# A change to a kernel

A Trainium2 kernel in raw Bass. Each change is traced through the code before it is run; then its result is given, and at the end why.

## The inputs

From the reference program:

~~~python
D_MODEL = 1024
BATCH = 1
SEQ = 256
DEPTH = 1
N_HEADS = 8
QK_NOPE_DIM = 64
QK_ROPE_DIM = 32
V_HEAD_DIM = 64
Q_LORA_RANK = 256
KV_LORA_RANK = 256
ROPE_THETA = 10000.0
ATTN_WIDTH = N_HEADS * V_HEAD_DIM
Q_BLOCK = 128
FOURIER_GROUPS = 8
FOURIER_GROUP_DIM = 64
FOURIER_WIDTH = FOURIER_GROUPS * FOURIER_GROUP_DIM
N_BRANCHES = 2
N_EXPERT_GROUPS = 4
EXPERTS_PER_GROUP = 8
N_EXPERTS = N_EXPERT_GROUPS * EXPERTS_PER_GROUP
TOP_K_INNER = 2
D_EXPERT = 256
N_ADA = 6
EPS = 1e-6
IN_SIZES = (Q_LORA_RANK, KV_LORA_RANK, QK_ROPE_DIM, FOURIER_WIDTH, N_BRANCHES * D_MODEL)
IN_SPLITS = tuple(int(v) for v in np.cumsum(IN_SIZES)[:-1])
IN_COLS = int(sum(IN_SIZES))
DEPTH_2 = 2
GRID_W = 64
CTX_LEN = 256
HEAD_DIM = 64
NA_HEADS = D_MODEL // 2 // HEAD_DIM
NA_WIN_ROWS = 8
NA_WIN_COLS = 16
DIFF_HEAD_DIM = 64
DIFF_V_DIM = 2 * DIFF_HEAD_DIM
DIFF_HEADS = D_MODEL // 2 // DIFF_V_DIM
NA_WIDTH = NA_HEADS * HEAD_DIM
DIFF_QK_WIDTH = DIFF_HEADS * 2 * DIFF_HEAD_DIM
N_MOD = 9
def setup_inputs(seed=0):
    out = dict(first_inputs(seed))
    for name, value in second_inputs(seed + 1).items():
        if name != "x":
            out[name + "_2"] = value
    return out
def setup_inputs(seed=0):
    import zlib
    import numpy as np
    out = dict(_drawn_inputs(seed))
    spreads = {}
    factors = {'g_norm_mix': 8.0,
     'g_q_lat': 8.0,
     'g_kv_lat': 8.0,
     'b_gates': 8.0,
     'g_norm_ffn': 2.821,
     'b_router_group': 6.133,
     'b_router_expert': 8.0,
     'na_rpb_2': 6.134}
    for name, (base, spread) in spreads.items():
        noise = np.random.default_rng([zlib.crc32(name.encode()), seed]).standard_normal(out[name].shape)
        drawn = base * np.exp(spread * noise) if base else spread * noise
        out[name] = __import__('jax').numpy.asarray(drawn.astype(out[name].dtype))
    for name, factor in factors.items():
        out[name] = (out[name] * factor).astype(out[name].dtype)
    return out
~~~

## The kernel

This version passes the check below. Parts that the changes do not touch are left out, as marked.

~~~python
import concourse.bass as bass
from concourse import mybir
from contextlib import ExitStack
import numpy as np
P = 128
D = 1024
KD = D // P
S = 256
TB = S // P
EPS = 1e-6
H1, NOPE, ROPE, VD = 8, 64, 32, 64
QKD = NOPE + ROPE
# ... lines 13 to 15 left out
NEXP = NG * NE8
FU = 256
D_FF = 2816
FF_UNITS = D_FF // FU
# ... lines 20 to 25 left out
SLOTS = 3
UNIT_PAGES = 3
MSLOTS = 2
ADA, FIN, MOD0, MOD1 = 0, 48, 64, 136
NMOD = 208
_o = 0
VCOL = {}
# ... lines 33 to 45 left out
NPAGES = _n
MOD_AT, _n = {}, 0
for _name, _c in (("first", 8), ("gates", 13), ("moe", NEXP), ("ctx_ff", FF_UNITS), ("ff00", FF_UNITS),
                  ("mixer", 1), ("ff01", FF_UNITS), ("ff10", FF_UNITS), ("cin", 6)):
    MOD_AT[_name] = _n
# ... lines 51 to 53 left out
MOE_ADA = (FIN + 16) // 2 - MOD_AT["moe"]
MOE_CTX = MOE_ADA + 10
assert 2 * (MOD_AT["moe"] + MOE_CTX - 1) >= MOD0 + 16
def build(nc, pages, mpages, acts, vecs, mbias, small):
# ... lines 58 to 60 left out
    with ctx:
        def sb(name, shape, dt=f32):
            return ctx.enter_context(nc.sbuf_tensor(name, shape, dt))
        sems = {}
        def sem(name):
            if name not in sems:
                sems[name] = ctx.enter_context(nc.semaphore(name))
            return sems[name]
# ... lines 69 to 73 left out
        HT = sb("HT", [P, KD, S])
        CT = sb("CT", [P, KD, S])
        YH = sb("YH", [P, KD, S], f32r)
        YL = sb("YL", [P, KD, S], f32r)
        YCH = sb("YCH", [P, KD, S], f32r)
        YCL = sb("YCL", [P, KD, S], f32r)
        XR = sb("XR", [P, KD, S])
        RT = sb("RT", [P, 2 * S])
        NA_ = sb("NA_", [P, KD])
        HG = sb("HG", [P, KD])
        MODT = sb("MODT", [P, NMOD, 2])
        MB = sb("MB", [P, NMOD, 2])
        V = sb("V", [P, NVEC])
# ... lines 87 to 93 stand in the diff
        HL = sb("HL", [P, 2, S], f32r)
        IDENT = sb("IDENT", [P, P])
        ROTB = sb("ROTB", [P, P])
# ... lines 97 to 150 left out
        PS = [ctx.enter_context(nc.psum_tensor(f"bank{b}", [P, 512], f32)) for b in range(8)]
        ACC, GU, MODB, MISC = (0, 1, 2, 3), (4, 5), 6, 7
# ... lines 153 to 156 left out
        s_page = sem("page_used")
        s_macc = sem("mod_summed")
        s_modp = sem("mod_product")
        s_tile = sem("tile_done")
        s_fa = sem("act_read_tile")
        s_fd = sem("dve_read_tile")
        s_modev = sem("mod_taken")
        s_hid = sem("hid_done")
        s_hx = sem("hid_step")
        s_mx = sem("mod_step")
        s_mk, s_msk = sem("mask_product"), sem("mask_copied")
        s_silu = sem("silu_done")
        s_sq = sem("norm_squares")
        s_rt, s_ri, s_xr, s_yf, s_y = (sem("norm_root"), sem("norm_coef"), sem("norm_scaled"), sem("norm_result"),
                                         sem("norm_split"))
        s_ac, s_dc = sem("act_chain"), sem("dve_chain")
        tiles, order = {}, []
        freed = {"act": 0, "dve": 0}
        done = [0]
        def tile(name, n, banks, reader, page=None, own=None, free=None):
            for i in range(n):
                ends = page(i) if callable(page) else None if page is None else page + i
                if own is not None:
                    ready = own
                elif ends is None:
                    done[0] += 1
                    ready = (s_tile, done[0])
                else:
                    ready = (s_page, ends + 1)
                if free is not None:
                    rel = free(i)
                else:
                    freed[reader] += 1
                    rel = ({"act": s_fa, "dve": s_fd}[reader], freed[reader])
                b = banks[i % len(banks)]
                tiles[name, i] = (b, ready, rel)
                order.append((name, i))
        PA = PAGE_AT
# ... lines 195 to 222 left out
        tile("wout", 4, (0, 1), "dve", PA["wout"])
        tile("ss1", 1, (MISC,), "act")
        tile("rt", 1, (0,), "dve")
# ... lines 226 to 232 stand in the diff
        sums("acc_00", PA["ff00"] + FF_UNITS * UNIT_PAGES - 1)
        tile("kac0", 1, (4,), "act")
        tile("ss6", 1, (MISC,), "act")
# ... lines 236 to 266 left out
        tile("aout", 4, (2, 3), "dve", PA["aout"])
        tile("ss7", 1, (MISC,), "act")
        sums("acc_01", PA["ff01"] + FF_UNITS * UNIT_PAGES - 1)
        tile("ss8", 1, (MISC,), "act")
# ... lines 271 to 276 left out
        tile("cout", 4, (0, 1), "dve", PA["cout"])
# ... lines 278 to 280 left out
        prev_free, last = {}, {}
# ... lines 282 to 285 left out
        def bank(name, i=0):
            return PS[tiles[name, i][0]]
        def opened(pe, name, i=0):
            if prev_free[name, i] is not None:
                pe.wait_ge(*prev_free[name, i])
            return bank(name, i)
        def filled(eng, name, i=0):
            eng.wait_ge(*tiles[name, i][1])
            return bank(name, i)
        OPERANDS = {"y": (YH, YL), "yc": (YCH, YCL)}
        NORMS = [
# ... lines 297 to 304 left out
            (HT, "y", "norm_g", 24, MOD1 + 8, MOD1, 0),
            (HT, "y", "norm_g", 32, MOD1 + 32, MOD1 + 24, 0),
            (HT, "y", "norm_g", 40, MOD1 + 56, MOD1 + 48, 0),
# ... lines 308 to 324 stand in the diff
            u = 0
            for j, (n, vectors) in enumerate(parts):
# ... lines 327 to 333 stand in the diff
                if n % 2:
                    unit(u + n - 1, 0, vectors)
                if j < len(between):
# ... lines 337 to 340 left out
        def _(sp):
            def page(p, i=0):
                if p >= SLOTS:
                    sp.wait_ge(s_lo, i * 2 * UNIT_PAGES + (p + 1 - SLOTS))
                sp.dma_start(raw[:, p % SLOTS, :], pages[i * 2 * UNIT_PAGES + p]).then_inc(slot[p % SLOTS], 16)
# ... lines 346 to 382 left out
        def _(pool):
            def rest(p, i=0):
                pool.wait_ge(s_hi, i * SLOTS + (p + 1))
                nc.gpsimd.tensor_tensor(WL[:, p % SLOTS, :], raw[:, p % SLOTS, :], WH[:, p % SLOTS, :].bitcast(f32),
                                        ALU.subtract).then_inc(s_lo, 1)
# ... lines 388 to 393 left out
        def _(pe):
            mm = nc.tensor.matmul
# ... lines 396 to 403 left out
            def arrived(p, i=0):
                pe.wait_ge(s_lo, i * 2 * UNIT_PAGES + (p + 1))
                return WH[:, p % SLOTS, :], WL[:, p % SLOTS, :]
            def shaped(pair, pattern, **sizes):
                return [x.rearrange(pattern, **sizes) for x in pair]
            def mod_product(m, i=0, nv=1):
                pe.wait_ge(s_macc, i * 2 + (m + 1))
                if m:
                    pe.wait_ge(s_modev, i * 2 + m)
                for b in range(2):
                    for vi in range(nv):
# ... lines 415 to 435 stand in the diff
                if inc:
                    last.then_inc(s_page, 1)
                return last
            Y, YC = (YH, YL), (YCH, YCL)
# ... lines 440 to 449 stand in the diff
                        pe.wait_ge(*rel)
                def unit(u, i, vectors):
                    p, U = p0 + UNIT_PAGES * u, u0 + u
                    if routed:
                        pe.wait_ge(sem("cmask"), i * 2 + (u + 1))
                        pe.wait_ge(s_modev, i * 2 + (MOD_AT[name] + u - 1))
                        mm(PS[MODB][:, 0:S], ONES[0:NEXP, :], CMASK[:, u % 2, :], start=True, stop=True,
                           skip_group_check=True).then_inc(s_mk, 1)
# ... lines 458 to 466 stand in the diff
                        last.then_inc(s_page, 1)
# ... lines 468 to 493 stand in the diff
                last_read.clear()
                for b in range(8):
                    last_read[b] = None
# ... lines 497 to 502 left out
            for m in range(MOD_AT["gates"]):
                mod_product(m)
            norm(0)
# ... lines 506 to 512 stand in the diff
            last.then_inc(s_tile, 1)
            for q in range(2):
                linear(PA["win_f"] + q, opened(pe, "f", q), Y)
# ... lines 516 to 520 left out
            last.then_inc(s_tile, 1)
# ... lines 522 to 528 left out
            for t in range(4):
# ... lines 530 to 534 left out
                last.then_inc(s_tile if t < 3 else s_page, 1)
# ... lines 536 to 539 left out
            for t in range(2):
# ... lines 541 to 545 left out
                last.then_inc(s_tile if t < 1 else s_page, 1)
# ... lines 547 to 549 left out
            for t in range(TB):
# ... lines 551 to 554 left out
                last.then_inc(s_tile if t < TB - 1 else s_page, 1)
            mod_product(m)
            m += 1
            pe.wait_ge(s_fa, tiles["qh3", 0][2][1])
# ... lines 559 to 573 left out
            def turn1(h):
# ... lines 575 to 580 left out
                last.then_inc(s_tile, 1)
# ... lines 582 to 599 left out
            pe.wait_ge(s_fd, tiles["f", 1][2][1])
            for t in range(4):
# ... lines 602 to 606 left out
                last.then_inc(s_tile, 1)
            pe.wait_ge(s_fd, tiles["fd", 3][2][1])
            for t in range(2):
# ... lines 610 to 615 left out
                last.then_inc(s_tile, 1)
            for t, (nm, x) in enumerate((("bra", [a[:, 0:4, :] for a in Y]), ("brf", [a[:, 4:8, :] for a in Y]))):
# ... lines 618 to 621 left out
                for q in range(4):
                    ps = opened(pe, nm, q)
                    linear(PA["br"] + 2 * t + q // 2, ps, x, k_tiles=4, wcol=512, off=(q % 2) * S, inc=(q % 2 == 1))
            for q in range(4):
# ... lines 626 to 633 stand in the diff
                    last = mm(ps[:, t * 64:t * 64 + NG + NEXP], XR[:, k, t * P:(t + 1) * P], WRT[:, k, :],
                              start=(k == 0), stop=(k == KD - 1))
            last.then_inc(s_tile, 1)
            ps = opened(pe, "ct")
            pe.wait_ge(sem("comb"), 1)
            for t in range(TB):
                last = nc.tensor.transpose(ps[0:NEXP, t * P:(t + 1) * P], RW[:, 7, t * NEXP:(t + 1) * NEXP], IDENT[:])
            last.then_inc(s_tile, 1)
            def context_norm():
# ... lines 643 to 658 stand in the diff
                linear(PA["proj_a"] + q, opened(pe, "kax", q), Y, ready=(lambda k: y_ready(6, k)) if q == 0 else None)
            def keys(nm, base):
# ... lines 661 to 663 left out
            def values(nm, base):
                for q in range(2):
# ... lines 666 to 672 left out
                    last.then_inc(s_page, 1)
# ... lines 674 to 676 left out
            def turn2(name, semn, a, src):
# ... lines 678 to 681 left out
                last.then_inc(s_tile, 1)
            for a in range(NA_N + 1):
                if a < NA_N:
                    h, qb = a // TB, a % TB
                    o = HD * (h % 2)
                    if a == 0:
                        pe.wait_ge(s_fa, tiles["qa", 1][2][1])
                        pe.wait_ge(s_fd, tiles["va1", 1][2][1])
                    ps = opened(pe, f"sa{a}")
                    mm(ps[:, :], QA[o:o + HD, h // 2, qb * P:(qb + 1) * P], KA[o:o + HD, h // 2, :],
                       start=True, stop=True).then_inc(s_tile, 1)
# ... lines 693 to 711 left out
            pe.wait_ge(s_fa, tiles["kb1", 1][2][1])
            pe.wait_ge(sem("in_mid"), 16 * N_MID)
            for t in range(4):
# ... lines 715 to 718 left out
                last.then_inc(s_tile, 1)
            for a in range(DF_N + 1):
                if a < DF_N:
# ... lines 722 to 724 left out
                    for mp in range(2):
                        o = HD * mp
                        ps = opened(pe, f"sd{2 * a + mp}")
                        mm(ps[:, :], QA[o:o + HD, h, qb * P:(qb + 1) * P], KA[o:o + HD, h, :],
                           start=True, stop=True).then_inc(s_tile, 1)
                if a >= 1:
# ... lines 731 to 733 left out
                    if qb == 1:
# ... lines 735 to 739 left out
                        last.then_inc(s_tile, 1)
            for t in range(2):
                ps = opened(pe, "sssub", t)
                pe.wait_ge(sem("sub_sq"), t + 1)
                mm(ps[:, :], ONES[:], XR[:, 2 * t:2 * t + 2, :].rearrange("p a t -> p (a t)"),
                   start=True, stop=True).then_inc(s_tile, 1)
            for q in range(4):
                ps = opened(pe, "aout", q)
# ... lines 748 to 760 stand in the diff
                linear(PA["cin"] + 8 + q, opened(pe, "cb", q), Y)
                if q < 3:
                    mod_product(MOD_AT["cin"] + 3 + q)
            for q in range(4):
# ... lines 765 to 773 stand in the diff
            chain = [0]
            def link(ins):
                chain[0] += 1
                ins.then_inc(s_ac, 1)
                act.wait_ge(s_ac, chain[0])
# ... lines 779 to 809 stand in the diff
                    act.wait_ge(s_page, i * 2 * UNIT_PAGES + (p + 1 - SLOTS))
                act.wait_ge(slot[p % SLOTS], i * (2 * UNIT_PAGES // SLOTS * 16) + 16 * (p // SLOTS + 1))
                f(WH[:, p % SLOTS, :], raw[:, p % SLOTS, :], ACT.Copy).then_inc(s_hi, 1)
            at = [0]
            def after(p):
                while at[0] <= min(p + SLOTS, NPAGES - 1):
                    split(at[0])
                    at[0] += 1
            def ff_pass(name, between=()):
                p0, u0, n, src, routed, acc, parts = PASSES[name]
                assert at[0] == p0 + SLOTS
                def unit(u, i, vectors):
                    p = p0 + UNIT_PAGES * u
                    if routed:
                        act.wait_ge(s_mk, i * 2 + (u + 1))
                        if u or not isinstance(i, int):
                            act.wait_ge(s_hid, i * 4 + (2 * (u0 + u) + 2))
                        f(MSK[:], PS[MODB][:, 0:S], ACT.Copy).then_inc(s_msk, 1)
                    for j in range(2):
                        act.wait_ge(s_page, i * 2 * UNIT_PAGES + (p + j + 1))
# ... lines 830 to 839 stand in the diff
                act.dma_start(dst, src).then_inc(sem(s_in), 16)
            act.wait_ge(sem("in_vecs"), 16)
            f(CA[:].rearrange("p k v -> p v k"), V[:, VCOL["c"]:VCOL["c"] + 24].rearrange("p (v k) -> p v k", v=3),
              ACT.Silu).then_inc(sem("silu_c"), 1)
            for dst, src, s_in in ((POSI, small["pos"].partition_broadcast(QKD), "in_small"),
# ... lines 845 to 852 left out
                act.dma_start(dst, src).then_inc(sem(s_in), 16)
# ... lines 854 to 862 left out
            free(f(QL[:, KL:2 * KL, :], ps[:, :].rearrange("p (a t) -> p a t", a=2), ACT.Copy), "kv")
            after(PA["win_kv"])
# ... lines 865 to 871 stand in the diff
            after(PA["win_f"])
            after(PA["win_f"] + 1)
# ... lines 874 to 877 left out
            for q in range(8):
                ps = filled(act, "g", q)
                for b in range(2):
                    j = 2 * q + b
                    last = f(G[:, j, :], ps[:, b * S:(b + 1) * S], ACT.Sigmoid,
                             bias=V[:, VCOL["b_gates"] + j:VCOL["b_gates"] + j + 1])
                free(last, "g", q)
                after(PA["win_g"] + q)
            for t in range(4):
                ps = filled(act, f"qh{t}")
                free(f(QK[:, 2 * t:2 * t + 2, :], ps[0:QKD, :].rearrange("p (a t) -> p a t", a=2), ACT.Copy,
                       scale=float(QKD) ** -0.5), f"qh{t}")
# ... lines 890 to 898 left out
            def copy1(h):
                ps = filled(act, f"pt{h}")
                f(PT1[:, h % 2, :, :], ps[:, :].rearrange("p (a t) -> p a t", a=2), ACT.Copy).then_inc(sem("pt1"), 1)
            for h in range(H1 + 1):
                if h < H1:
                    exp1(h)
                if h >= 1:
# ... lines 906 to 918 stand in the diff
            act.wait_ge(sem("rt_d2"), 1)
            f(RW[:, 1, 8:10], RW[:, 1, 8:10], ACT.Exp).then_inc(sem("rt_exp"), 1)
            act.wait_ge(sem("comb"), 1)
            act.dma_start(CT[:], acts[1]).then_inc(sem("in_ctx"), 16)
# ... lines 923 to 935 stand in the diff
            def two(ps):
                return ps[:, :].rearrange("p (a t) -> p a t", a=2)
# ... lines 938 to 985 left out
            for t in range(2):
                act.wait_ge(s_fd, tiles[f"od{2 * t + 1}", 0][2][1])
                if t == 0:
                    act.wait_ge(sem("na_split"), 1)
                f(XR[:, 2 * t:2 * t + 2, :], MG[:, 2 * t:2 * t + 2, :], ACT.Square).then_inc(sem("sub_sq"), 1)
            for t in range(2):
                ps = filled(act, "sssub", t)
# ... lines 993 to 1017 stand in the diff
            chain = [0]
            def link(ins):
# ... lines 1020 to 1022 left out
            def free(ins, name, i=0):
                assert tiles[name, i][2][0] == s_fd
                ins.then_inc(s_fd, 1)
# ... lines 1026 to 1029 left out
            def mod_sum(m, vectors, i=0):
                w = mraw[:, m % 2, :].rearrange("p (k n) -> p k n", k=KD)
                dve.wait_ge(mslot[m % 2], i * 16 + 16 * (m // 2 + 1))
                if m:
                    dve.wait_ge(s_macc, i * 2 + m)
                for k in range(KD):
                    if k:
                        dve.wait_ge(s_mx, i * 2 * (KD - 1) + ((KD - 1) * m + k))
                    for slot_v, vi in enumerate(vectors):
                        part, c = PS[MISC][:, slot_v * FU:(slot_v + 1) * FU], CA[:, k, vi:vi + 1]
                        out = MACC[:, m % 2, slot_v, :] if k == KD - 1 else part
                        if k == 0:
                            last = v.tensor_scalar(out, w[:, k, :], c, None, ALU.mult)
                        else:
                            last = v.scalar_tensor_tensor(out=out, in0=w[:, k, :], scalar=c, in1=part,
                                                          op0=ALU.mult, op1=ALU.add)
                    last.then_inc(s_mx if k < KD - 1 else s_macc, 1)
            def mod_take(m, i=0, nv=1):
# ... lines 1048 to 1050 left out
                v.tensor_tensor(cols(MODT), PS[MODB][:, S:S + 4].rearrange("p (b v) -> p b v", v=2)[:, :, 0:nv], cols(MB),
                                ALU.add).then_inc(s_modev, 1)
            def mod_step(m, vectors=(1,), i=0):
                mod_sum(m, vectors, i)
                mod_take(m - 1, i, len(vectors))
# ... lines 1056 to 1062 stand in the diff
                    v.scalar_tensor_tensor(out=NA_[:], in0=MODT[:, sc:sc + KD, vi], scalar=1.0,
                                           in1=vec(gname, goff, KD), op0=ALU.add, op1=ALU.mult)\
                        .then_inc(sem("norm_gain"), 1)
                dve.wait_ge(sem("norm_gain"), n + 1)
# ... lines 1067 to 1080 stand in the diff
            def residual(name, coef):
                dst, col = coef
                for q in range(4):
# ... lines 1084 to 1094 left out
            def ff_pass(name, between=()):
                p0, u0, n, src, routed, acc, parts = PASSES[name]
                steps = 3 if routed else 2
                hx0 = hx[0]
                def mask(u, e):
                    v.tensor_scalar(CMASK[:, u % 2, :], COMBT, IDENT[0:NEXP, bass.ds(e, 1)], None, ALU.mult)\
                        .then_inc(sem("cmask"), 1)
                if routed:
                    mask(0, 0)
                def unit(u, i, vectors):
                    U = u0 + u
                    for j in range(2):
                        done = [hx0 + steps * (2 * u + j)]
                        def step(ins):
                            done[0] += 1
                            ins.then_inc(s_hx, 1)
                            dve.wait_ge(s_hx, i * 4 * steps + done[0])
                        dve.wait_ge(s_silu, i * 4 + (2 * U + j + 1))
                        sil, hid = SIL[:, j, :], PS[GU[j]][:, S:2 * S]
                        step(v.tensor_tensor(hid, hid, sil, ALU.mult))
                        if routed:
                            if j == 0:
                                dve.wait_ge(s_msk, i * 2 + (u + 1))
                            step(v.tensor_tensor(hid, hid, MSK[:], ALU.mult))
                        step(v.tensor_copy(HH[:, j, :], hid))
                        v.tensor_tensor(HL[:, j, :], hid, HH[:, j, :].bitcast(f32), ALU.subtract).then_inc(s_hid, 1)
                    if routed:
# ... lines 1122 to 1133 stand in the diff
            v.memset(ONES[:], 1.0).then_inc(sem("ones"), 1)
            dve.wait_ge(sem("ones"), 1)
            dve.wait_ge(sem("in_mb"), 16)
# ... lines 1137 to 1142 left out
            dve.wait_ge(s_modev, MOD_AT["gates"])
# ... lines 1144 to 1147 left out
            v.tensor_reduce(LAMT[:, 0:2], LAMV[:, 0:4:2, :], AX.X, ALU.add).then_inc(sem("lam_dot"), 1)
# ... lines 1149 to 1172 left out
            dve.wait_ge(*tiles["sslat", 0][2])
            link(v.reciprocal(RT[:], RT[:]))
            for half in range(2):
# ... lines 1176 to 1181 left out
                split(QL[:, k, :], OPERANDS["yc"], k).then_inc(sem("lat_n"), 1)
# ... lines 1183 to 1254 left out
                split(G[:, k, :], OPERANDS["yc"], k).then_inc(sem("merged"), 1)
# ... lines 1256 to 1304 left out
            v.tensor_tensor(RW[:, 1, 8:10], m2, m1, ALU.subtract).then_inc(sem("rt_d2"), 1)
# ... lines 1306 to 1317 left out
            for t in range(TB):
                cw = RW[:, 7, t * NEXP:(t + 1) * NEXP].rearrange("p (g e) -> p g e", g=NG)
                last = v.tensor_tensor(cw, oh[:, t, :].unsqueeze(2).broadcast_to([P, NG, NE8]),
                                       oh1[:, t:t + 1, :].broadcast_to([P, NG, NE8]), ALU.mult)
                if t == 0:
                    link(last)
# ... lines 1324 to 1335 stand in the diff
            for q in range(2):
                for c in range(2):
                    ps = filled(dve, f"va{q}", c)
# ... lines 1339 to 1369 left out
            for t in range(4):
# ... lines 1371 to 1376 left out
                dve.wait_ge(*tiles["rotb", t][2])
            v.memset(ST[:, 31:32], 0.0).then_inc(sem("rope2"), 1)
            split(XR[:, 0:4, :], OPERANDS["y"], slice(0, 4)).then_inc(sem("na_split"), 1)
# ... lines 1380 to 1401 left out
            dve.wait_ge(*tiles["od3", 0][2])
            mod_sum(MOD_AT["mixer"], (1,))
            for t in range(2):
                dve.wait_ge(*tiles["sssub", t][2])
# ... lines 1406 to 1409 left out
                split(MG[:, k, :], OPERANDS["y"], slice(4 + 2 * t, 6 + 2 * t)).then_inc(sem("sub_norm"), 1)
            residual("aout", (HT, modcol(MOD0 + 40)))
            norm(7)
# ... lines 1413 to 1421 stand in the diff
                ps = filled(dve, f"ch{q}")
                dve.wait_ge(*tiles[f"cg{q}", 0][2])
                free(v.tensor_tensor(UU[:, 2 * q:2 * q + 2, 1:S + 1], two(ps), CG[:, 2 * q:2 * q + 2, :], ALU.mult), f"ch{q}")
                mod_step(MOD_AT["cin"] + q)
            dve.wait_ge(*tiles["ch3", 0][2])
# ... lines 1427 to 1435 left out
            for q in range(4):
# ... lines 1437 to 1439 left out
                dve.wait_ge(*tiles["cb", q][2])
                split(BV[:, k, :], OPERANDS["yc"], k).then_inc(sem("bv_done"), 1)
# ... lines 1442 to 1461 left out
def kernel(**inputs):
# ... lines 1463 to 1466 left out
    def put(name, x, at=0, width=PAGE):
# ... lines 1468 to 1485 left out
    moe = np.concatenate([_ff_pages(a["w_expert_gate"][0, e], a["w_expert_up"][0, e], a["w_expert_down"][0, e])
# ... lines 1487 to 1499 left out
    bg, cg, hh = (_page_k(a["conv_w_in_2"][0][:, i * D:(i + 1) * D]) for i in range(3))
# ... lines 1501 to 1533 left out
    norm = 1.0 / np.sqrt(S * 64.0)
# ... lines 1535 to 1565 left out
~~~

## The check

Each version is built for the chip and then run in the instruction-level simulator with its race detector on. The run must end, and the outputs must be finite and agree with the reference within bounds. A version can fail by a data race, a semaphore race, a deadlock, NaN or inf, wrong values, a read of memory that it has not written, or a refusal by the build. The simulator fills memory that was never written with NaN and refuses most reads of bytes that still belong to an earlier tile.

## Change 1, to the kernel above

~~~diff
--- before.py
+++ after.py
@@ -87,7 +87,6 @@
         CA = sb("CA", [P, KD, 3])
         EPSC = sb("EPSC", [P, 1])
         ONES = sb("ONES", [P, P])
-        ZW = sb("ZW", [P, P], bf16)
         SIL = sb("SIL", [P, 2, S])
         MSK = sb("MSK", [P, S])
         HH = sb("HH", [P, 2, S], f32r)
@@ -226,7 +225,7 @@
         tile("ct", 1, (1,), "dve")
         tile("ss2", 1, (MODB,), "act")
         sums("acc_moe", PA["moe"] + NEXP * UNIT_PAGES - 1)
-        tile("ss3", 1, (MISC,), "act")
+        tile("ss3", 1, (MODB,), "act")
         tile("ss4", 1, (MODB,), "act")
         sums("acc_ctx", PA["ctx_ff"] + FF_UNITS * UNIT_PAGES - 1)
         tile("ss5", 1, (MODB,), "act")
@@ -308,17 +307,20 @@
             (HT, None, "g_fin2", 0, None, None, 0),
         ]
         NCH = 4
+        PLAIN = (0, 1)
+        TAIL = {"ff01": 8, "ff10": 9, "ff11": 11}
         SPLITS = [sum(1 for x in NORMS[:n] if x[1] in OPERANDS) for n in range(len(NORMS) + 1)]
         N_SMALL, N_MID = 12, 4
-        MID_NORM = {"ctx_ff": "ss4", "ff00": "ss5"}
+        MID_NORM = {"ctx_ff": ((1, "ss3"), (3, "ss4")), "ff00": ((2, "ss5"),), "ff01": (), "ff10": ()}
         PASSES, _u = {}, 0
         for name, n, src, routed, acc, parts in (
-                ("moe", NEXP, "y", True, "acc_moe", ((MOE_ADA, (0,)), (MOE_CTX - MOE_ADA, (1, 2)), (NEXP - MOE_CTX, (1, 2)))),
-                ("ctx_ff", FF_UNITS, "yc", False, "acc_ctx", ((2, (1,)), (FF_UNITS - 2, (1,)))),
-                ("ff00", FF_UNITS, "y", False, "acc_00", ((2, (1,)), (FF_UNITS - 2, (1,)))),
-                ("ff01", FF_UNITS, "y", False, "acc_01", ((FF_UNITS, (1,)),)),
-                ("ff10", FF_UNITS, "y", False, "acc_10", ((FF_UNITS, (1,)),)),
-                ("ff11", FF_UNITS, "y", False, "acc_11", ((FF_UNITS, ()),))):
+                ("moe", NEXP, "y", True, "acc_moe", ((1, (0,)), (MOE_ADA - 1, (0,)), (MOE_CTX - MOE_ADA, (1, 2)),
+                                                     (NEXP - MOE_CTX, (1, 2)))),
+                ("ctx_ff", FF_UNITS, "yc", False, "acc_ctx", ((1, (1,)), (2, (1,)), (FF_UNITS - 4, (1,)), (1, (1,)))),
+                ("ff00", FF_UNITS, "y", False, "acc_00", ((1, (1,)), (1, (1,)), (FF_UNITS - 2, (1,)))),
+                ("ff01", FF_UNITS, "y", False, "acc_01", ((2, (1,)), (FF_UNITS - 2, (1,)))),
+                ("ff10", FF_UNITS, "y", False, "acc_10", ((2, (1,)), (FF_UNITS - 2, (1,)))),
+                ("ff11", FF_UNITS, "y", False, "acc_11", ((2, ()), (FF_UNITS - 2, ())))):
             PASSES[name] = (PA[name], _u, n, src, routed, acc, parts)
             _u += n
         def units(eng, parts, unit, between=()):
@@ -327,7 +329,7 @@
                 if n == 2:
                     unit(u, 0, vectors)
                     unit(u + 1, 0, vectors)
-                else:
+                elif n > 2:
                     with eng.Fori(0, n // 2) as i:
                         unit(u, i, vectors)
                         unit(u + 1, i, vectors)
@@ -415,21 +417,36 @@
                         last = mm(PS[MODB][:, S + 2 * b + vi:S + 2 * b + vi + 1], MACC[:, m % 2, vi, b * P:(b + 1) * P],
                                   ONES[:, 0:1], start=True, stop=True, skip_group_check=True)
                 last.then_inc(s_modp, 1)
+            def norm_chunk(n, c):
+                ps = opened(pe, f"ss{n}") if c == 0 else bank(f"ss{n}")
+                pe.wait_ge(s_sq, NCH * n + c + 1)
+                for k in (2 * c, 2 * c + 1):
+                    last = mm(ps[:, 0:S], ONES[:], XR[:, k, :], start=(k == 0), stop=(k == KD - 1), skip_group_check=True)
+                if c == NCH - 1:
+                    last.then_inc(s_tile, 1)
             def norm(n):
-                ps = opened(pe, f"ss{n}")
+                for c in range(NCH):
+                    norm_chunk(n, c)
+            def y_ready(n, k=KD - 1):
+                pe.wait_ge(s_y, KD * SPLITS[n] + k + 1)
+            def first_page(n, ps, x, w):
                 for k in range(KD):
-                    if k % 2 == 0:
-                        pe.wait_ge(s_sq, NCH * n + k // 2 + 1)
-                    last = mm(ps[:, 0:S], ONES[:], XR[:, k, :], start=(k == 0), stop=(k == KD - 1))
-                last.then_inc(s_tile, 1)
-            def y_ready(n, k=KD - 1):
-                pe.wait_ge(s_y, NCH * SPLITS[n] + k // 2 + 1)
+                    pe.wait_ge(s_yf, KD * n + k + 1)
+                    for h in range(2):
+                        o = ps[:, h * S:(h + 1) * S]
+                        mm(o, w(0, k, h), x[0][:, k, :], start=(k == 0 and h == 0), stop=False, skip_group_check=True)
+                        mm(o, w(1, k, h), x[0][:, k, :], start=False, stop=False, skip_group_check=True)
+                    y_ready(n, k)
+                    for h in range(2):
+                        last = mm(ps[:, h * S:(h + 1) * S], w(0, k, h), x[1][:, k, :], start=False, stop=(k == KD - 1),
+                                  skip_group_check=True)
+                return last
             def linear(p, ps, x, ready=None, k_tiles=KD, wcol=FU, off=0, inc=True):
                 w = shaped([a[:, 0:k_tiles * wcol] for a in arrived(p)], "p (k n) -> p k n", k=k_tiles)
                 for b in range(2):
                     c = off + b * P
                     for k in range(k_tiles):
-                        if ready is not None and b == 0 and k % 2 == 0:
+                        if ready is not None and b == 0:
                             ready(k)
                         last = mm3(ps[:, b * S:(b + 1) * S], [a[:, k, c:c + P] for a in w], [a[:, k, :] for a in x],
                                    k == 0, k == k_tiles - 1)
@@ -440,10 +457,8 @@
             def ff_pass(name, norm_of, between=()):
                 p0, u0, n, src, routed, acc, parts = PASSES[name]
                 x = OPERANDS[src]
+                tail = TAIL[name] if name in TAIL else None
                 before(acc)
-                for b in range(4):
-                    ps = opened(pe, acc, b)
-                    mm(ps[:, :], ZW[:], ZW[:, 0:1].broadcast_to([P, 512]), start=True, stop=True, skip_group_check=True)
                 for b in GU:
                     rel = last_read[b]
                     if rel is not None:
@@ -458,9 +473,12 @@
                     for j in range(2):
                         w = shaped(arrived(p + j, i), "p (k g n) -> p k g n", k=KD, g=2)
                         pe.wait_ge(s_hid, i * 4 + (2 * U + j + 1))
+                        if u == 0 and j == 0 and norm_of not in PLAIN:
+                            first_page(norm_of, PS[GU[j]], x, lambda a, k, g: w[a][:, k, g, :]).then_inc(s_page, 1)
+                            continue
                         for g in range(2):
                             for k in range(KD):
-                                if u == 0 and j == 0 and g == 0 and k % 2 == 0:
+                                if u == 0 and j == 0 and g == 0:
                                     y_ready(norm_of, k)
                                 last = mm3(PS[GU[j]][:, g * S:(g + 1) * S], [a[:, k, g, :] for a in w],
                                            [a[:, k, :] for a in x], k == 0, k == KD - 1)
@@ -468,26 +486,27 @@
                     if vectors:
                         if routed:
                             pe.wait_ge(s_msk, i * 2 + (u + 1))
-                        elif u >= 2 and name in MID_NORM:
-                            pe.wait_ge(*tiles[MID_NORM[name], 0][2])
+                        else:
+                            for at_unit, ss in MID_NORM[name]:
+                                if u >= at_unit:
+                                    pe.wait_ge(*tiles[ss, 0][2])
                         mod_product(MOD_AT[name] + u - 1, i, len(vectors))
                     w = shaped(arrived(p + 2, i), "p (j n) -> p j n", j=2)
                     def down(b, j):
+                        if u == 0 and j == 0 and b % 2 == 0:
+                            opened(pe, acc, b // 2)
                         return mm3(PS[ACC[b // 2]][:, (b % 2) * S:(b % 2 + 1) * S],
-                                   [a[:, j, b * P:(b + 1) * P] for a in w], (HH[:, j, :], HL[:, j, :]), False, True)
-                    if u == n - 1:
-                        pe.wait_ge(s_hid, 2 * U + 4)
+                                   [a[:, j, b * P:(b + 1) * P] for a in w], (HH[:, j, :], HL[:, j, :]),
+                                   u == 0 and j == 0 and b % 2 == 0, True)
+                    for j in range(2):
+                        pe.wait_ge(s_hid, i * 4 + (2 * U + j + 3))
                         for b in range(KD):
-                            for j in range(2):
-                                last = down(b, j)
-                            if b % 2 and b < KD - 1:
+                            last = down(b, j)
+                            if u == n - 1 and j == 1 and b % 2 and b < KD - 1:
                                 last.then_inc(s_tile, 1)
-                    else:
-                        for j in range(2):
-                            pe.wait_ge(s_hid, i * 4 + (2 * U + j + 3))
-                            for b in range(KD):
-                                last = down(b, j)
                     last.then_inc(s_page, 1)
+                    if u == n - 1 and tail is not None:
+                        norm(tail)
                 units(pe, parts, unit, between)
             last_read = {}
             def before(name):
@@ -506,7 +525,7 @@
             linear(PA["win_q"], opened(pe, "q"), Y, ready=lambda k: y_ready(0, k))
             linear(PA["win_kv"], opened(pe, "kv"), Y)
             pe.wait_ge(sem("in_small"), 16 * N_SMALL)
-            pe.wait_ge(s_yf, NCH)
+            pe.wait_ge(s_yf, KD)
             ps = opened(pe, "kr")
             for k in range(KD):
                 last = mm(ps[NOPE:QKD, 0:S], WKR[:, k, :], XR[:, k, :], start=(k == 0), stop=(k == KD - 1))
@@ -626,8 +645,10 @@
                 ps = opened(pe, "wout", q)
                 linear(PA["wout"] + q, ps, YC,
                        ready=(lambda k: pe.wait_ge(sem("merged"), k // 2 + 1)) if q == 0 else None)
-            norm(1)
-            pe.wait_ge(s_yf, 2 * NCH)
+                if q:
+                    norm_chunk(1, q - 1)
+            norm_chunk(1, NCH - 1)
+            pe.wait_ge(s_yf, 2 * KD)
             ps = opened(pe, "rt")
             for t in range(TB):
                 for k in range(KD):
@@ -643,16 +664,14 @@
                 pe.wait_ge(s_modev, MOD_AT["moe"] + MOE_CTX - 1)
                 norm(2)
                 pe.wait_ge(*tiles["ss2", 0][2])
-            ff_pass("moe", 1, (lambda: None, context_norm))
-            norm(3)
-            def mid_norm(name, n):
-                pe.wait_ge(s_modev, MOD_AT[name] + 1)
+            ff_pass("moe", 1, (lambda: None, lambda: None, context_norm))
+            def mid_norm(name, u, n):
+                pe.wait_ge(s_modev, MOD_AT[name] + u - 1)
                 norm(n)
-            ff_pass("ctx_ff", 2, (lambda: mid_norm("ctx_ff", 4),))
-            ff_pass("ff00", 4, (lambda: mid_norm("ff00", 5),))
+            ff_pass("ctx_ff", 2, (lambda: mid_norm("ctx_ff", 1, 3), lambda: mid_norm("ctx_ff", 3, 4)))
+            ff_pass("ff00", 4, (lambda: None, lambda: mid_norm("ff00", 2, 5)))
             mod_product(MOD_AT["mixer"] - 1)
-            y_ready(5)
-            linear(PA["proj_a"], opened(pe, "kac0"), YC, inc=False).then_inc(s_tile, 1)
+            linear(PA["proj_a"], opened(pe, "kac0"), YC, inc=False, ready=lambda k: y_ready(5, k)).then_inc(s_tile, 1)
             norm(6)
             linear(PA["proj_a"] + 1, opened(pe, "kac1"), YC, inc=False).then_inc(s_tile, 1)
             for q in range(2):
@@ -748,13 +767,18 @@
                 if q == 0:
                     pe.wait_ge(sem("sub_norm"), 2)
                 linear(PA["aout"] + q, ps, Y)
-            norm(7)
+                if q:
+                    norm_chunk(7, q - 1)
+            norm_chunk(7, NCH - 1)
             ff_pass("ff01", 7)
-            norm(8)
             ff_pass("ff10", 8)
-            norm(9)
             for q in range(4):
-                linear(PA["cin"] + 2 * q, opened(pe, f"cg{q}"), Y, ready=lambda k: y_ready(9, k))
+                ps = opened(pe, f"cg{q}")
+                if q == 0:
+                    w = shaped(arrived(PA["cin"]), "p (k n) -> p k n", k=KD)
+                    first_page(9, ps, Y, lambda a, k, h: w[a][:, k, h * P:(h + 1) * P]).then_inc(s_page, 1)
+                else:
+                    linear(PA["cin"] + 2 * q, ps, Y)
                 linear(PA["cin"] + 2 * q + 1, opened(pe, f"ch{q}"), Y)
                 mod_product(MOD_AT["cin"] - 1 + q)
             for q in range(4):
@@ -765,9 +789,10 @@
                 ps = opened(pe, "cout", q)
                 linear(PA["cout"] + q, ps, YC,
                        ready=(lambda k: pe.wait_ge(sem("bv_done"), k // 2 + 1)) if q == 0 else None)
-            norm(10)
+                if q:
+                    norm_chunk(10, q - 1)
+            norm_chunk(10, NCH - 1)
             ff_pass("ff11", 10)
-            norm(11)
         @block.scalar
         def _(act):
             f = nc.scalar.activation
@@ -779,31 +804,36 @@
             def free(ins, name, i=0):
                 assert tiles[name, i][2][0] is s_fa or tiles[name, i][2][0] == s_fa
                 ins.then_inc(s_fa, 1)
-            def norm(n, src_ready=None):
-                norm_squares(n, src_ready)
+            def norm(n, source=None, page=None):
+                norm_squares(n, source, page)
                 norm_result(n)
-            def norm_squares(n, src_ready=None):
+            def norm_squares(n, source=None, page=None):
                 src = NORMS[n][0]
                 if n:
-                    act.wait_ge(s_yf, NCH * n)
-                    act.wait_ge(s_y, NCH * SPLITS[n])
+                    act.wait_ge(s_yf, KD * n)
+                    act.wait_ge(s_y, KD * SPLITS[n])
                 for c in range(NCH):
-                    if src_ready is not None:
-                        src_ready(c)
+                    if source is not None:
+                        act.wait_ge(s_fd, tiles[source, c][2][1])
                     f(XR[:, 2 * c:2 * c + 2, :], src[:, 2 * c:2 * c + 2, :], ACT.Square).then_inc(s_sq, 1)
+                    if page is not None and c < NCH - 1:
+                        after(page + c)
             def norm_result(n):
                 src, dst, _, _, sc, sh, vi = NORMS[n]
                 ps = filled(act, f"ss{n}")
                 free(f(RT[:, 0:S], ps[:, 0:S], ACT.Sqrt, bias=EPSC[:, 0:1], scale=1.0 / D), f"ss{n}")
-                out = HT if dst == "h" else XR
-                for c in range(NCH):
-                    act.wait_ge(s_xr, NCH * n + c + 1)
-                    for k in (2 * c, 2 * c + 1):
-                        if sh is None:
-                            last = f(out[:, k, :], XR[:, k, :], ACT.Copy, scale=NA_[:, k:k + 1])
-                        else:
-                            last = f(out[:, k, :], XR[:, k, :], ACT.Identity, scale=NA_[:, k:k + 1],
-                                     bias=MODT[:, sh + k, vi:vi + 1])
+                if sh is None:
+                    return
+                out = HT if dst == "h" else XR if n in PLAIN else OPERANDS[dst][0]
+                for k in range(KD):
+                    if n in PLAIN:
+                        if k % 2 == 0:
+                            act.wait_ge(s_xr, KD * n + k + 2)
+                        last = f(out[:, k, :], XR[:, k, :], ACT.Identity, scale=NA_[:, k:k + 1],
+                                 bias=MODT[:, sh + k, vi:vi + 1])
+                    else:
+                        act.wait_ge(s_xr, KD * n + k + 1)
+                        last = f(out[:, k, :], XR[:, k, :], ACT.Identity, bias=MODT[:, sh + k, vi:vi + 1])
                     last.then_inc(s_yf, 1)
             def split(p, i=0):
                 if p >= SLOTS:
@@ -830,10 +860,10 @@
                         f(SIL[:, j, :], PS[GU[j]][:, 0:S], ACT.Silu).then_inc(s_silu, 1)
                         if p + j + SLOTS < NPAGES:
                             split(p + j + SLOTS, i)
-                    if p + 2 + SLOTS < NPAGES:
+                    if p + 2 + SLOTS < NPAGES and not (u == n - 1 and name in TAIL):
                         split(p + 2 + SLOTS, i)
                 units(act, parts, unit, between)
-                at[0] = p0 + UNIT_PAGES * n + SLOTS
+                at[0] = p0 + UNIT_PAGES * n + SLOTS - (1 if name in TAIL else 0)
             def soft_exp(out, ps, bias, total):
                 return f(out, ps, ACT.Exp, bias=bias, accum_out=total)
             for dst, src, s_in in ((V[:], vecs, "in_vecs"), (HT[:], acts[0], "in_x"), (MB[:], mbias, "in_mb")):
@@ -865,7 +895,7 @@
             ps = filled(act, "kr")
             free(f(QK[NOPE:QKD, 8, :], ps[NOPE:QKD, 0:S], ACT.Copy), "kr")
             act.wait_ge(s_fa, tiles["kv", 0][2][1])
-            act.wait_ge(s_y, NCH)
+            act.wait_ge(s_y, KD)
             f(XR[:, 0:4, :], QL, ACT.Square).then_inc(sem("lat_sq"), 1)
             ps = filled(act, "sslat")
             free(f(RT[:, :], ps[:, :], ACT.Sqrt, bias=EPSC[:, 0:1], scale=1.0 / LORA), "sslat")
@@ -906,13 +936,7 @@
                     copy1(h - 1)
             for q in range(4):
                 after(PA["br"] + q)
-            def residual_chunk(name, page=None):
-                def wait(c):
-                    act.wait_ge(s_fd, tiles[name, c][2][1])
-                    if page is not None and c < NCH - 1:
-                        after(page + c)
-                return wait
-            norm(1, residual_chunk("wout", PA["wout"]))
+            norm(1, "wout", PA["wout"])
             after(PA["wout"] + 3)
             act.wait_ge(sem("rt_gd"), 1)
             link(f(RW[:, 1, 0:8], RW[:, 1, 0:8], ACT.Exp))
@@ -923,13 +947,15 @@
             def context_squares():
                 act.wait_ge(sem("in_ctx"), 16)
                 norm_squares(2)
-            ff_pass("moe", (context_squares, lambda: norm_result(2)))
-            norm(3, residual_chunk("acc_moe"))
-            norm_squares(4)
-            ff_pass("ctx_ff", (lambda: norm_result(4),))
-            norm_squares(5, residual_chunk("acc_ctx"))
-            ff_pass("ff00", (lambda: norm_result(5),))
-            norm_squares(6, residual_chunk("acc_00"))
+            def state_norm():
+                norm_result(3)
+                norm_squares(4)
+            ff_pass("moe", (lambda: None, context_squares, lambda: norm_result(2)))
+            norm_squares(3, "acc_moe")
+            ff_pass("ctx_ff", (state_norm, lambda: norm_result(4)))
+            norm_squares(5, "acc_ctx")
+            ff_pass("ff00", (lambda: None, lambda: norm_result(5)))
+            norm_squares(6, "acc_00")
             for dst, src in ((BT0, small["bt"][:, 0:BTN]), (BT1, small["bt"][:, BTN:]), (CSB, small["csb"]),
                              (ROTB[:], small["rotb"])):
                 act.dma_start(dst, src).then_inc(sem("in_mid"), 16)
@@ -993,25 +1019,28 @@
                 if t == 1:
                     act.wait_ge(sem("sub_norm"), 1)
                 free(f(RT[:, :], ps[:, :], ACT.Sqrt, bias=EPSC[:, 0:1], scale=1.0 / P), "sssub", t)
-            norm(7, residual_chunk("aout", PA["aout"]))
+            norm(7, "aout", PA["aout"])
             after(PA["aout"] + 3)
             ff_pass("ff01")
-            norm(8, residual_chunk("acc_01"))
+            norm(8, "acc_01")
+            after(PA["ff10"] - 1)
             ff_pass("ff10")
-            norm(9, residual_chunk("acc_10"))
+            norm(9, "acc_10")
+            after(PA["cin"] - 1)
             for q in range(4):
                 free(f(CG[:, 2 * q:2 * q + 2, :], two(filled(act, f"cg{q}")), ACT.Copy), f"cg{q}")
                 after(PA["cin"] + 2 * q)
                 after(PA["cin"] + 2 * q + 1)
             for q in range(4):
                 after(PA["cin"] + 8 + q)
-            norm(10, residual_chunk("cout", PA["cout"]))
+            norm(10, "cout", PA["cout"])
             after(PA["cout"] + 3)
             ff_pass("ff11")
-            norm(11, residual_chunk("acc_11"))
-            act.wait_ge(s_yf, NCH * 12)
-            act.dma_start(small["out"], XR[:]).then_inc(sem("stored"), 16)
-            act.wait_ge(sem("stored"), 16)
+            norm(11, "acc_11")
+            for c in range(NCH):
+                act.wait_ge(s_xr, KD * 11 + 2 * c + 2)
+                act.dma_start(small["out"][:, 2 * c:2 * c + 2, :], XR[:, 2 * c:2 * c + 2, :]).then_inc(sem("stored"), 16)
+            act.wait_ge(sem("stored"), 16 * NCH)
         @block.vector
         def _(dve):
             v = nc.vector
@@ -1056,7 +1085,7 @@
             def norm(n):
                 src, dst, gname, goff, sc, sh, vi = NORMS[n]
                 if n:
-                    dve.wait_ge(s_yf, NCH * n)
+                    dve.wait_ge(s_yf, KD * n)
                 if sc is None:
                     v.tensor_copy(NA_[:], vec(gname, goff, KD)).then_inc(sem("norm_gain"), 1)
                 else:
@@ -1067,14 +1096,27 @@
                 dve.wait_ge(*tiles[f"ss{n}", 0][2])
                 v.reciprocal(RT[:, 0:S], RT[:, 0:S]).then_inc(s_ri, 1)
                 dve.wait_ge(s_ri, n + 1)
-                for c in range(NCH + 2):
-                    if c < NCH:
-                        v.tensor_tensor(XR[:, 2 * c:2 * c + 2, :], src[:, 2 * c:2 * c + 2, :],
-                                        RT[:, 0:S].unsqueeze(1).broadcast_to([P, 2, S]), ALU.mult).then_inc(s_xr, 1)
-                    if c >= 2 and dst in OPERANDS:
-                        dve.wait_ge(s_yf, NCH * n + c - 1)
-                        k = slice(2 * c - 4, 2 * c - 2)
-                        split(XR[:, k, :], OPERANDS[dst], k).then_inc(s_y, 1)
+                if n in PLAIN:
+                    for c in range(NCH + 2):
+                        if c < NCH:
+                            v.tensor_tensor(XR[:, 2 * c:2 * c + 2, :], src[:, 2 * c:2 * c + 2, :],
+                                            RT[:, 0:S].unsqueeze(1).broadcast_to([P, 2, S]), ALU.mult).then_inc(s_xr, 2)
+                        if c >= 2:
+                            dve.wait_ge(s_yf, KD * n + 2 * c - 2)
+                            k = slice(2 * c - 4, 2 * c - 2)
+                            split(XR[:, k, :], OPERANDS[dst], k).then_inc(s_y, 2)
+                    return
+                for k in range(KD + 2):
+                    if k < KD:
+                        v.scalar_tensor_tensor(out=XR[:, k, :], in0=src[:, k, :], scalar=NA_[:, k:k + 1], in1=RT[:, 0:S],
+                                               op0=ALU.mult, op1=ALU.mult).then_inc(s_xr, 1)
+                    if k >= 2 and dst in OPERANDS:
+                        q = k - 2
+                        hi, lo = OPERANDS[dst]
+                        dve.wait_ge(s_yf, KD * n + q + 1)
+                        v.scalar_tensor_tensor(out=lo[:, q, :], in0=XR[:, q, :], scalar=MODT[:, sh + q, vi:vi + 1],
+                                               in1=hi[:, q, :].bitcast(f32), op0=ALU.add, op1=ALU.subtract)\
+                            .then_inc(s_y, 1)
             def split(x, pair, k):
                 link(v.tensor_copy(pair[0][:, k, :], x))
                 return v.tensor_tensor(pair[1][:, k, :], x, pair[0][:, k, :].bitcast(f32), ALU.subtract)
@@ -1122,12 +1164,12 @@
                         mask(u + 1, i * 2 + (u + 1))
                     if vectors:
                         mod_take(MOD_AT[name] + u - 1, i, len(vectors))
-                        mod_sum(MOD_AT[name] + u, vectors, i)
+                        if not (u == n - 1 and name in TAIL):
+                            mod_sum(MOD_AT[name] + u, vectors, i)
                 units(dve, parts, unit, between)
                 hx[0] += steps * 2 * n
             hx = [0]
             v.memset(EPSC[:], EPS).then_inc(sem("eps"), 1)
-            v.memset(ZW[:], 0.0)
             v.memset(SIL[:, 0, :], 0.0).then_inc(s_hid, 1)
             v.memset(SIL[:, 1, :], 0.0).then_inc(s_hid, 1)
             v.memset(MACC[:], 0.0)
@@ -1324,12 +1366,11 @@
             last.then_inc(sem("comb"), 1)
             free(v.tensor_copy(COMBT, filled(dve, "ct")[0:NEXP, 0:S]), "ct")
             dve.wait_ge(*tiles["ct", 0][2])
-            ff_pass("moe", (lambda: None, lambda: norm(2)))
+            ff_pass("moe", (lambda: None, lambda: None, lambda: norm(2)))
             residual("acc_moe", (HT, modcol(ADA + 40)))
-            norm(3)
-            ff_pass("ctx_ff", (lambda: norm(4),))
+            ff_pass("ctx_ff", (lambda: norm(3), lambda: norm(4)))
             residual("acc_ctx", (CT, half_gate(MOD0 + 16, 1)))
-            ff_pass("ff00", (lambda: norm(5),))
+            ff_pass("ff00", (lambda: None, lambda: norm(5)))
             residual("acc_00", (HT, half_gate(MOD0 + 16, 0)))
             mod_take(MOD_AT["mixer"] - 1)
             norm(6)
@@ -1413,9 +1454,11 @@
             ff_pass("ff01")
             residual("acc_01", (HT, half_gate(MOD0 + 64, 0)))
             norm(8)
+            mod_sum(MOD_AT["ff10"] - 1, (1,))
             ff_pass("ff10")
             residual("acc_10", (HT, half_gate(MOD1 + 16, 0)))
             norm(9)
+            mod_sum(MOD_AT["cin"] - 1, (1,))
             link(v.memset(UU[:, :, 0:1], 0.0))
             link(v.memset(UU[:, :, S + 1:S + 2], 0.0))
             for q in range(4):
~~~

### Trace

1. The hunks, in order:
- ZW (SBUF, bf16) goes. Tile `ss3` moves from bank 7 (MISC) to bank 6 (MODB).
- PLAIN, TAIL, MID_NORM and the `parts` tuples change. `units` handles n == 1 without a Fori.
- PE gains `norm_chunk`, `first_page` and a per-k `y_ready`. The zero matmuls into banks 0-3 go, and `down` carries its own start.
- Norms 1, 7 and 10 interleave with their projections. Norms 8, 9 and 11 move into the last unit. Norm 3 moves into `ctx_ff`.
- ACT `norm_result` writes the high operand YH/YCH directly. s_yf, s_y and s_xr count KD per norm.
- ACT's last `split` of a TAIL pass moves behind the norm. The output goes out in four DMAs.
- DVE norm fuses the gain and writes the low part. The last `mod_sum` is postponed.

2. Parts. MOD_AT is first 0, gates 8, moe 21, ctx_ff 53, ff00 64, mixer 75, ff01 76, ff10 87, cin 98. MOE_ADA = 32-21 = 11 and MOE_CTX = 21. The moe parts are 1, 10, 10, 11: unit 0 direct, 1..10 in five trips, 11..20 in five trips, 21..30 in five trips, 31 direct. ctx_ff is 1+2+7+1 = 11, with unit 10 direct. ff00 is 1+1+9 and the others are 2+9, also with unit 10 direct. Is `u == 0` or `u == n - 1` ever tested inside a Fori body for the wrong trip? Base values there are 1/2, 11/12, 21/22, 3/4 or 2/3, so never.

3. The accumulator without ZW. At u=0, j=0, b=0, `down` starts with True: the bank's bits clear and columns 0:256 are written. At b=1 start is False over clear bits, so columns 256:512 are overwritten and then added to. At j=1 everything adds. The Trainium skill's PSUM page gives this idiom: first_mm only on the first matmul in the bank, with disjoint columns for the other group. `opened` runs for b=0,2,4,6 before each first write, so the wait for the earlier reader remains. The body of `mm3` is left out; it already took False starts on these banks.

4. `first_page`. Bank 4 gets start at k=0, h=0 only, and h=1 overwrites clear bits. Three products per k match a high/low split: wh·xh, wl·xh, wh·xl. xh waits s_yf at 8n+k+1 and xl waits s_y at 8·SPLITS+k+1. The `continue` skips nothing needed, as s_page is incremented on the returned matmul. For cg0 the page view is 8·256 = 2048 wide, the same as the gate/up view 8·2·128.

5. Norm 3 in bank 6. DVE at ctx_ff unit 0 takes m=52, so s_modev reaches 53. PE waits `MOD_AT[name] + u - 1` = 53 with u=1 before `norm(3)`, so `mod_take` has left bank 6. In unit 1, `mod_product` first waits for `ss3` freed by ACT. Norm 4 waits 55, reached by DVE in unit 2 (m=54), and unit 3 waits for `ss4`. Norm 5 waits 65, from ff00 unit 1 (m=64). No mod_product lies between the eight matmuls of such a norm, so none clears its bits. The moe mask copy was already awaited through s_msk.

6. Tile order. Declared: ss2, acc_moe, ss3, ss4, acc_ctx, ss5, acc_00, kac0, ss6. PE increments s_tile in the same order: three for acc_moe at b=1,3,5 of j=1, then ss3 after ctx_ff unit 0, then ss4. ACT frees ss2, ss3, ss4, ss5 in order. Both counters agree.

7. Counts. PLAIN: four s_xr increments of 2 make 8, eight s_yf of 1, four s_y of 2. Others up to norm 10: eight of each, except s_y when dst is "h", which SPLITS excludes. ACT waits 8n+k+2 at even k, met by chunk k/2. Norm 11 waits 88+2c+2, reaching 96. It raises no s_yf and nothing later waits on it. Is an increment of 2 on a compute instruction legal? The Trainium skill's overview states compute semaphores go by 1, as a key constraint beside the DMA's 16. `then_inc` takes the amount as an argument and no printed line limits it. This remains a risk, not a shown failure.

8. Operand overwrites. ACT now writes YH/YCH. Does PE still read the old contents? `norm_result(n)` first waits for `ss{n}`. Norm 2 writes YC after wout's reads, and norm 4 writes Y after moe's. Norm 5 writes YC after ctx_ff's, and norm 6 writes Y after ff00's. Norm 7's last chunk follows aout q=3. Norms 8 and 9 follow the last gate/up reads of their pass. Each ss completion comes after those reads in PE order, and the TensorE page says matmuls complete in program order.

9. XR, RT, NA_, HT. DVE writes XR[k] from src, NA_ and RT; ACT adds the shift into high; DVE waits s_yf before reading XR[q] and high[q]. The next squares wait for s_yf and s_y of all earlier norms. For norm 3, ACT overwrites HT[k] only after s_xr for that k, when DVE has read it. `norm_squares(4)` waits s_yf 32. DVE's NA_ write waits 8n, and norm_gain orders the read. Norms 0 and 1 leave the full value in XR, which `kr` and `rt` read.

10. Tail norms and bank 7. In ff01 unit 10, DVE takes m=85 and skips `mod_sum(86)`. The earlier sum, m=85, was complete before PE's `mod_product(85)`, so `norm(8)` finds no DVE access to bank 7. The later `mod_sum(MOD_AT["ff10"] - 1)` is m=86, after norm(8), when ACT has read ss8. For cin it is m=97. In ff10 unit 0, PE's product of 86 waits s_macc 87, reachable. The banks of ss9, ss10 and ss11 are left out.

11. Deadlock at the tail? The last s_page increment precedes `norm(tail)`. DVE can therefore finish the residual, ACT squares its chunks, and PE proceeds. ACT did not split the third page ahead; `after(PA["ff10"] - 1)` splits exactly ff10+2, and at becomes ff10+3 = p0+SLOTS, so the assertion holds. The first page of ff10 was split in ff01 unit 10, so `first_page` does not need the postponed one. The same holds for cin.

12. Interleaved wout. PE after q=1 waits for square 0, which needs s_fd for wout 0, released once page wout+0 is done. Page wout+3 is split after square 0 and s_page wout+1. No cycle arises. Bank 7 is written while DVE is in the residual; residual's inner lines are left out.

13. Modulation columns. Norm 8 needs chunks 68..75 and norm 9 needs 80..87, all taken before their passes end. FIN's last chunk 31 is taken in moe unit 11, before norm 3. ZW has no remaining printed use, and its memset carried no increment.

14. Weighing. The riskiest new access is ACT's direct write to YH/YCH, closed by `filled(act, f"ss{n}")`. Next is the bankwide start in `down`, closed by `opened` and the b=0-before-b=1 order. The remaining doubt is the increment of 2 and the omitted lines. The forecast is that the version runs through with right values.

Verdict before the run: it passes the check (chance of passing: 80 in 100).

### Result

The version passed the check. It also gave the right result on a Trainium2 chip.

## Why change 1 passed

A near version failed with a data race:

~~~text
PsumBankConflict: PSUM bank conflict (core 0): PE WRITE(bank7) and the earlier DVE WRITE(bank7) both use PSUM bank 7, partitions 0-31, and nothing orders them: the earlier instruction is DVE instruction #1155 and engine PE is only synchronized with DVE instructions through #1150.
[cut]
~~~

From that version to this one:

~~~diff
--- before.py
+++ after.py
@@ -226,5 +226,5 @@
         tile("ss2", 1, (MODB,), "act")
         sums("acc_moe", PA["moe"] + NEXP * UNIT_PAGES - 1)
-        tile("ss3", 1, (MISC,), "act")
+        tile("ss3", 1, (MODB,), "act")
         tile("ss4", 1, (MODB,), "act")
         sums("acc_ctx", PA["ctx_ff"] + FF_UNITS * UNIT_PAGES - 1)
@@ -312,10 +312,10 @@
         SPLITS = [sum(1 for x in NORMS[:n] if x[1] in OPERANDS) for n in range(len(NORMS) + 1)]
         N_SMALL, N_MID = 12, 4
-        MID_NORM = {"ctx_ff": ("ss4", 3), "ff00": ("ss5", 2), "ff01": ("ss7", 0), "ff10": ("ss8", 0)}
+        MID_NORM = {"ctx_ff": ((1, "ss3"), (3, "ss4")), "ff00": ((2, "ss5"),), "ff01": (), "ff10": ()}
         PASSES, _u = {}, 0
         for name, n, src, routed, acc, parts in (
                 ("moe", NEXP, "y", True, "acc_moe", ((1, (0,)), (MOE_ADA - 1, (0,)), (MOE_CTX - MOE_ADA, (1, 2)),
                                                      (NEXP - MOE_CTX, (1, 2)))),
-                ("ctx_ff", FF_UNITS, "yc", False, "acc_ctx", ((1, (1,)), (2, (1,)), (FF_UNITS - 3, (1,)))),
+                ("ctx_ff", FF_UNITS, "yc", False, "acc_ctx", ((1, (1,)), (2, (1,)), (FF_UNITS - 4, (1,)), (1, (1,)))),
                 ("ff00", FF_UNITS, "y", False, "acc_00", ((1, (1,)), (1, (1,)), (FF_UNITS - 2, (1,)))),
                 ("ff01", FF_UNITS, "y", False, "acc_01", ((2, (1,)), (FF_UNITS - 2, (1,)))),
@@ -487,6 +487,8 @@
                         if routed:
                             pe.wait_ge(s_msk, i * 2 + (u + 1))
-                        elif u >= MID_NORM[name][1]:
-                            pe.wait_ge(*tiles[MID_NORM[name][0], 0][2])
+                        else:
+                            for at_unit, ss in MID_NORM[name]:
+                                if u >= at_unit:
+                                    pe.wait_ge(*tiles[ss, 0][2])
                         mod_product(MOD_AT[name] + u - 1, i, len(vectors))
                     w = shaped(arrived(p + 2, i), "p (j n) -> p j n", j=2)
@@ -667,5 +669,5 @@
                 pe.wait_ge(s_modev, MOD_AT[name] + u - 1)
                 norm(n)
-            ff_pass("ctx_ff", 2, (lambda: norm(3), lambda: mid_norm("ctx_ff", 3, 4)))
+            ff_pass("ctx_ff", 2, (lambda: mid_norm("ctx_ff", 1, 3), lambda: mid_norm("ctx_ff", 3, 4)))
             ff_pass("ff00", 4, (lambda: None, lambda: mid_norm("ff00", 2, 5)))
             mod_product(MOD_AT["mixer"] - 1)
~~~

The easiest place to break was norm 3, which now runs between units 0 and 1 of `ctx_ff`. In unit 0 DVE runs `mod_take` for m=52, then `mod_sum` for m=53. That sum builds its partial result in `PS[MISC]`, bank 7, and PE does not wait for it until unit 1's `mod_product`. So, with no added wait for that sum, norm 3 is safe only outside bank 7: `tile("ss3", 1, (MODB,), "act")`.

In bank 6 the neighbour is `mod_take`. `mid_norm("ctx_ff", 1, 3)` waits for s_modev 53, which the m=52 take raises. Unit 1's `mod_product` then waits for ACT's release of ss3, through the `MID_NORM` entry `(1, "ss3")`.

The near version kept ss3 in MISC and called a bare `norm(3)`. Its message names PE and DVE writes in bank 7, with PE ordered only through #1150. DVE #1155 is likely a write of `mod_sum` for m=53.

Its parts 1+2+8 would also have put unit 10 inside the Fori, where `u == n - 1` is never true, so three s_tile increments of acc_ctx would be missing (not run). The new 7+1 makes unit 10 direct.

The deciding rule, that two engines' accesses to one bank and quadrant must be ordered, comes from the message and the Trainium skill's PSUM page.

The trace in hindsight. The forecast was right. Step 5 decided it: 53+1-1 = 53 for norm 3, 53+3-1 = 55 for norm 4 and 64+2-1 = 65 for norm 5, each met by the take it names. It did not say what DVE does in bank 7 at that moment, which is what the near version met. Step 2 closed the near version's other danger by finding unit 10 direct in 1+2+7+1.

The run settles step 7's doubt: increments of 2 on s_xr and s_y were accepted in the simulator and on the chip here, although the Trainium skill's overview says compute semaphores go by 1.

Steps 3, 10 and 12 rested partly on left-out lines: the body of `mm3`, the banks of ss9 to ss11, and the residual's inner lines.

To carry over. When a PE norm moves in between units that also run a modulation sum, list what the other engines read or write in that norm's PSUM bank after the last semaphore PE has waited for. Then check both the wait before the norm and the wait before the bank's next writer.
